# One hybrid transformer step: latent attention, gated convolution, adaptive norm, MLP

A Trainium2 kernel in Tile, and a series of changes to it. Each change is traced through the code, then its result is given.

The kernel normalises and modulates `x`, projects it to low-rank queries, keys and gates, runs paged decode and causal prompt attention, and ends with a squared-ReLU MLP and a final norm. `split` turns an fp32 operand into an `h` and an `l` part, and in `mmk` a product is summed by TensorE in PSUM from three matmuls. In the opening phase the loop over `k` streams halves of `wada` through `half`, forms the modulation with `ada_mm` and `ada_fin`, applies it with `mod_split`, and accumulates the first projections in the tiles of `accs`. In that phase PSUM is four slots under tag `mm` plus one each for `S`, `tp`, `o` and `o2`. Pools hand a slot from one tile of a tag to the next after the last access, and semaphores derived from the traced reads and writes order the engines.

## The inputs

The reference program's inputs, by name, type and shape:

~~~text
x_prompt: float32 [1, 1024, 1024]
x_sample: float32 [8, 8, 1024]
cache_ckv: float32 [1, 160, 128, 256]
cache_krope: float32 [1, 160, 128, 64]
state_conv: float32 [1, 8, 2, 1024]
page_table: int32 [8, 16]
c_prompt: float32 [1, 1024]
c_sample: float32 [8, 1024]
w_ada: float32 [1, 1024, 6144]
b_ada: float32 [1, 6144]
g_attn: float32 [1, 1024]
w_in: float32 [1, 1024, 5824]
g_q: float32 [1, 384]
w_q_b: float32 [1, 384, 1536]
g_kv: float32 [1, 256]
w_kv_b: float32 [1, 256, 2048]
conv_w: float32 [1, 3, 1024]
w_o: float32 [1, 1024, 1024]
g_mlp: float32 [1, 1024]
w_1: float32 [1, 1024, 4096]
w_2: float32 [1, 4096, 1024]
g_final: float32 [1024]
~~~

## The kernel

This version passes the check below. Parts that the changes do not touch are left out, as marked.

~~~python
from contextlib import ExitStack
import concourse.bass as bass
import concourse.tile as tile
from concourse import mybir
from concourse._compat import with_exitstack
from concourse.masks import make_identity
F32 = mybir.dt.float32
F32R = mybir.dt.float32r
I32 = mybir.dt.int32
AF = mybir.ActivationFunctionType
ALU = mybir.AluOpType
AX = mybir.AxisListType
PSUM = bass.MemoryType.PSUM
DRAM = bass.MemoryType.DRAM
P = 128
D = 1024
KT = D // P
TP = 1024
NSEQ = 8
NTOK = 8
NS = NSEQ * NTOK
T = TP + NS
CH = [(0, 364), (364, 362), (726, 362)]
NH = 8
QL = 384
CL = 256
FF = 4096
NPG = 16
PAST = 2048
NEWK = PAST + NS
EPS = 1e-6
SCALE = (128 + 64) ** -0.5
PG = 2
BK, BV = 3, 3
NB = 12
RQ, RD = 2.5, 3.8
C_GA, C_GM, C_GF, C_GQ, C_GKV, C_CW, C_BADA = 0, 8, 16, 24, 27, 29, 53
NCV = 101
@with_exitstack
def hybrid_step(ctx, tc, xT, cT, wada, cvec, win, wqbs, wqn, wqr, wuk, wuv, wukT, wo, w1, w2,
# ... lines 41 to 43 left out
    def pool(**k):
        if k.get("space") != DRAM:
            k["reuse_waits"] = "tile"
        return tc.tile_pool(**k)
    def scope():
        return ctx.enter_context(ExitStack())
    const = ctx.enter_context(pool(name="const", bufs=1))
    dram = ctx.enter_context(pool(name="dram", bufs=1, space=DRAM))
    def bc(ap, n):
        return ap.unsqueeze(len(ap.shape)).broadcast_to(list(ap.shape) + [n])
    def f(ap):
        return ap.bitcast(F32)
    def split(h, l, src, eng=None):
        nc.scalar.copy(h, src)
        (eng or nc.vector).tensor_tensor(l, src, f(h), ALU.subtract)
    def seqs(ap):
        return ap.rearrange("p (b t) -> p b t", t=NTOK)
    cv = const.tile([P, NCV], F32, name="cv")
    cin = const.tile([P, KT, 10], F32, name="cin")
    nc.sync.dma_start(cin, cT)
    nc.scalar.preload_act_table_set("natural_log_exp_and_others")
    ident = const.tile([P, P], F32, name="ident")
    make_identity(nc, ident)
    ones = const.tile([P, P], F32R, name="ones")
    nc.vector.memset(f(ones), 1.0)
    epsq = const.tile([P, 1], F32, name="epsq")
    nc.vector.memset(epsq, EPS)
    mod = const.tile([P, 24, 2, 10], F32, name="mod")
    cl = const.tile([P, KT, 64], F32R, name="cl")
    A1 = const.tile([P, KT, 10], F32, name="A1")
    A2 = const.tile([P, KT, 10], F32, name="A2")
    ga_d = dram.tile([NH, P, T], F32, name="ga_d")
    gbc_d = dram.tile([NH, P, T], F32, name="gbc_d")
    qa_d = dram.tile([P, 3, TP], F32, name="qa_d")
    ckv_d = dram.tile([P, 2, TP], F32, name="ckv_d")
    kr_d = dram.tile([P, TP], F32, name="kr_d")
    mg_d = dram.tile([NH, P, T], F32, name="mg_d")
    def load_w(wp, src, n=1024, eng=None):
        raw = wp.tile([P, 1024], F32, name="raw", tag="raw", bufs=2)
        nc.sync.dma_start(raw[:, :n], src)
        h = wp.tile([P, 1024], F32R, name="wh", tag="wh")
        l = wp.tile([P, 1024], F32R, name="wl", tag="wl")
        split(h[:, :n], l[:, :n], raw[:, :n], eng)
        return h, l
    def ones_sum(ps, ssum, wk, n):
        sh = wk.tile([P, 364], F32R, name="ssh", tag="ssh")
        sl = wk.tile([P, 364], F32R, name="ssl", tag="ssl")
        split(sh[:, :n], sl[:, :n], ssum)
        nc.tensor.matmul(ps[:, :n], ones, sh[:, :n], start=True, stop=False)
        nc.tensor.matmul(ps[:, :n], ones, sl[:, :n], start=False, stop=True)
    def rsqrt(r, ps, wk, n, C):
        y = wk.tile([P, 364], F32, name="rsy", tag="rsy")
        t = wk.tile([P, 364], F32, name="rst", tag="rst")
        nc.scalar.activation(y[:, :n], ps[:, :n], AF.Ln, bias=epsq, scale=1.0 / C)
        nc.scalar.activation(y[:, :n], y[:, :n], AF.Exp, scale=-0.5)
        nc.scalar.activation(t[:, :n], y[:, :n], AF.Square)
        nc.vector.scalar_tensor_tensor(t[:, :n], ps[:, :n], C * EPS, t[:, :n], ALU.add, ALU.mult)
        nc.vector.tensor_scalar(t[:, :n], t[:, :n], -0.5 / C, 1.5, ALU.mult, ALU.add)
        nc.vector.tensor_tensor(r, y[:, :n], t[:, :n], ALU.mult)
    def ada_load(wp, blk, eng=None):
        hs = []
        for q in range(2):
            h, l = load_w(wp, wada[blk, :, q * 1024:(q + 1) * 1024], 1024, eng if q else None)
            hs.append((h.rearrange("p (k n) -> p k n", k=4), l.rearrange("p (k n) -> p k n", k=4)))
        return hs
    def ada_mm(wk, mm, hs):
        ps = mm()
        i = 0
        for q in range(2):
            for k in range(4):
                for w in hs[q]:
                    nc.tensor.matmul(ps[:64, :256], cl[:, q * 4 + k, :], w[:, k, :],
                                     start=(i == 0), stop=(i == 15))
                    i += 1
        lo = wk.tile([10, 256], F32, name="adl", tag="adl", bufs=1)
        md = wk.tile([10, 256], F32, name="adm", tag="adm", bufs=1)
        nc.scalar.copy(lo, ps[32:42, :256])
        nc.vector.tensor_tensor(md, ps[0:10, :256], lo, ALU.add)
        return md
    def ada_fin(mm, blk, md):
        pt = mm()
        for s in range(2):
            nc.tensor.transpose(pt[:, s * 10:s * 10 + 10], md[:, s * P:(s + 1) * P], ident[:10, :10])
        b = cv[:, C_BADA + 2 * blk:C_BADA + 2 * blk + 2]
        nc.vector.tensor_tensor(mod[:, blk], pt[:, :20].rearrange("p (s c) -> p s c", s=2), bc(b, 10), ALU.add)
    def mod_split(uh, ul, x, r, A, B, c0, n, t, wk, pl=False):
        e = min(c0 + n, TP) - c0
        w = t[:, :e]
        nc.vector.scalar_tensor_tensor(w, x[:, :e], A[:, 0:1], r[:, :e], ALU.mult, ALU.mult)
        if pl:
            nc.scalar.activation(w, w, AF.Identity, bias=B[:, 0:1])
            split(uh[:, :e], ul[:, :e], w, nc.gpsimd)
        else:
            nc.scalar.activation(uh[:, :e], w, AF.Identity, bias=B[:, 0:1])
            nc.vector.scalar_tensor_tensor(ul[:, :e], w, B[:, 0:1], f(uh[:, :e]), ALU.add, ALU.subtract)
        if c0 + n > TP:
            s = wk.tile([P, NS], F32, name="mss", tag="mss")
            tt = nc.gpsimd.tensor_tensor
            tt(s, x[:, e:n], r[:, e:n], ALU.mult)
            tt(seqs(s), seqs(s), bc(A[:, 1:9], NTOK), ALU.mult)
            tt(seqs(s), seqs(s), bc(B[:, 1:9], NTOK), ALU.add)
            nc.scalar.copy(uh[:, e:n], s)
            tt(ul[:, e:n], s, f(uh[:, e:n]), ALU.subtract)
    uh, ul = [], []
    def ch_of(t, c0, n):
        return t[c0] if isinstance(t, dict) else t[:, c0:c0 + n]
    def mmk(ps, n, w, c0, k):
        a, b = w[0][:, k * P:(k + 1) * P], w[1][:, k * P:(k + 1) * P]
        h, l = ch_of(uh[k], c0, n), ch_of(ul[k], c0, n)
        nc.tensor.matmul(ps[:, :n], a, h, start=(k == 0), stop=False)
        nc.tensor.matmul(ps[:, :n], a, l, start=False, stop=False)
        nc.tensor.matmul(ps[:, :n], b, h, start=False, stop=(k == KT - 1))
    def mm24(ps, n, w, c0):
        for k in range(KT):
            mmk(ps, n, w, c0, k)
    pb = scope()
    upool = pb.enter_context(pool(name="upool", bufs=1))
    for k in range(KT):
        uh.append(upool.tile([P, T], F32R, name=f"uh{k}"))
        ul.append(upool.tile([P, T], F32R, name=f"ul{k}"))
    psm = pb.enter_context(pool(name="psm", bufs=4, space=PSUM))
    psx = pb.enter_context(pool(name="psx", bufs=1, space=PSUM, side="right"))
    wp = pb.enter_context(pool(name="wp", bufs=3))
    wk = pb.enter_context(pool(name="wk", bufs=2))
    gw = pb.enter_context(pool(name="gw", bufs=1))
    pdc = scope()
    dc = pdc.enter_context(pool(name="dc", bufs=1, side="right"))
    def mm():
        return psm.tile([P, 512], F32, name="mm", tag="mm")
    def aux(tag):
        return psx.tile([P, 512], F32, name=tag, tag=tag)
    turns = {}
    def rot(*tags):
        turns[tags] = turns.get(tags, -1) + 1
        return aux(tags[turns[tags] % len(tags)])
    convs = wk.tile([P, NH, 9, 2], F32, name="convs", bufs=1)
    qs = dc.tile([P, 3, P], F32R, name="qs")
    kch = dc.tile([P, 2, NS], F32R, name="kch")
    kcl = dc.tile([P, 2, NS], F32R, name="kcl")
    krs = dc.tile([P, NS], F32R, name="krs")
    natn_h = dc.tile([P, CL], F32R, name="natn_h")
    natn_l = dc.tile([P, CL], F32R, name="natn_l")
    pa = scope()
    wka = pa.enter_context(pool(name="wka", bufs=1))
    px = scope()
    xp = px.enter_context(pool(name="xp", bufs=1))
    r1 = gw.tile([P, T], F32, name="r1", tag="cg")
    ssum = gw.tile([P, T], F32, name="ssum", tag="bz")
    xk = []
    for k in range(KT):
        x = gw.tile([P, T], F32, name="x7", tag="z") if k == KT - 1 else xp.tile([P, T], F32, name=f"x{k}")
        nc.sync.dma_start(x, xT[:, k])
        xk.append(x)
    nc.sync.dma_start(cv, cvec)
    qraw = dc.tile([P, 2, 1024], F32, name="qraw", tag="QLt")
    raws = [qraw[:, 0], qraw[:, 1], dc.tile([P, 1024], F32, name="raw2", tag="QRt")]
    hls = [(dc.tile([P, 1024], F32R, name="wah", tag="OLh"), dc.tile([P, 1024], F32R, name="wal", tag="OLl")),
           (uh[7], ul[7]), (uh[6], ul[6])]
    hq = {}
    def half(i):
        if i < 14:
            hl = hls[i % 3]
        else:
            hl = hls[0] if i == 14 else [gw.tile([P, 1024], F32R, name="w15", tag=t) for t in ("vb", "bz")]
        h, l = (t[:, :1024] for t in hl)
        nc.sync.dma_start(raws[i % 3], wada[i // 2, :, (i % 2) * 1024:(i % 2) * 1024 + 1024])
        split(h, l, raws[i % 3], nc.gpsimd if i % 2 else None)
        hq[i] = h.rearrange("p (k n) -> p k n", k=4), l.rearrange("p (k n) -> p k n", k=4)
    def rms_cols(dst, pt, wk, parts, n, C):
        st = list(range(0, n - P, P)) + [n - P]
        nb = len(st)
        for b, c in enumerate(st):
            for i, s in enumerate(parts):
                nc.tensor.matmul(pt[:, b:b + 1], s[:, c:c + P], f(ones)[:, :1], start=(i == 0), stop=(i == len(parts) - 1))
        y = wk.tile([P, 2, 9], F32, name="rcy", tag="rcy")
        r, t = y[:, 0, :nb], y[:, 1, :nb]
        nc.scalar.activation(r, pt[:, :nb], AF.Ln, bias=epsq, scale=1.0 / C)
        nc.scalar.activation(r, r, AF.Exp, scale=-0.5)
        nc.vector.tensor_tensor(t, r, r, ALU.mult)
        nc.vector.scalar_tensor_tensor(t, pt[:, :nb], C * EPS, t, ALU.add, ALU.mult)
        nc.vector.tensor_scalar(t, t, -0.5 / C, 1.5, ALU.mult, ALU.add)
        nc.vector.tensor_tensor(r, r, t, ALU.mult)
        for b, c in enumerate(st):
            e = 0 if b < nb - 1 else st[b - 1] + P - c
            dg = wk.tile([P, P], F32, name="rcd", tag="rcd", bufs=2)
            nc.vector.tensor_scalar(dg, ident, r[:, b:b + 1], None, ALU.mult)
            nc.tensor.matmul(dst(c + e, P - e), f(ones), dg[:, e:], start=True, stop=True)
    sg = gw.tile([P, KT, 10], F32, name="sg", tag="sgx", bufs=2)
    nc.scalar.activation(sg, cin, AF.Exp, scale=-1.0)
    nc.vector.tensor_scalar(sg, sg, 1.0, None, ALU.add)
    nc.vector.reciprocal(sg, sg)
    nc.vector.tensor_tensor(sg, sg, cin, ALU.mult)
    nc.vector.memset(f(cl), 0.0)
    split(cl[:, :, 0:10], cl[:, :, 32:42], sg)
    half(0)
    half(1)
    wq = [load_w(wp, win[j], 1024, nc.gpsimd) for j in range(2)]
    sq = gw.tile([P, T], F32, name="sq", tag="vb")
    for k in range(KT):
        for a in (slice(0, T // 2), slice(T // 2, T)):
            if k == 0:
                nc.scalar.activation(ssum[:, a], xk[k][:, a], AF.Square)
            else:
                nc.scalar.activation(sq[:, a], xk[k][:, a], AF.Square)
                nc.vector.tensor_tensor(ssum[:, a], ssum[:, a], sq[:, a], ALU.add)
    pr1 = [mm() for _ in range(3)]
    rms_cols(lambda c, w: pr1[c // 512][:, c % 512:c % 512 + w], mm(), wka, [ssum], T, D)
    for q in range(3):
        w = min(512, T - q * 512)
        nc.scalar.copy(r1[:, q * 512:q * 512 + w], pr1[q][:, :w])
    for k in range(KT):
        if k < KT - 2:
            half(2 * k + 2)
        md = ada_mm(wk, lambda: aux("S"), [hq.pop(2 * k), hq.pop(2 * k + 1)])
        if k < KT - 2:
            half(2 * k + 3)
        elif k == KT - 2:
            half(14)
            half(15)
        ada_fin(lambda: aux("tp"), k, md)
        nc.vector.scalar_tensor_tensor(A1[:, k], mod[:, k, 0], 1.0, bc(cv[:, C_GA + k], 10), ALU.add, ALU.mult)
        mod_split(uh[k], ul[k], xk[k], r1, A1[:, k], mod[:, k, 1], 0, T, xk[k], wk)
        if k == 0:
            accs = [[mm() for _ in CH], [mm(), aux("o"), aux("o2")]]
        for w, acc in zip(wq, accs):
            for ps, (c0, n) in zip(acc, CH):
                mmk(ps, n, w, c0, k)
    px.close()
    px = scope()
    xp = px.enter_context(pool(name="xq", bufs=1))
    rt = xp.tile([P, 2, T], F32, name="rt")
    nc.sync.dma_start(rt, ropeT)
    qa = xp.tile([P, 3, T], F32, name="qa")
    kv = xp.tile([P, 2, T], F32, name="kv")
    rows = {}
    def low_norm(dst, row, n_t, C, gcol):
        for c0, n in CH:
            ps = aux("o")
            ones_sum(ps, row[:, c0:c0 + n], wka, n)
            r = wka.tile([P, 364], F32, name="lr", tag="lr")
            rsqrt(r[:, :n], ps, wka, n, C)
            for j in range(n_t):
                nc.vector.scalar_tensor_tensor(dst[:, j, c0:c0 + n], dst[:, j, c0:c0 + n],
                                               cv[:, gcol + j:gcol + j + 1], r[:, :n], ALU.mult, ALU.mult)
    def low_tile(kind, j, w, acc=None):
        dst = (qa, kv)[kind]
        if j == 0:
            rows[kind] = gw.tile([P, T], F32, name="lsum", tag=("bz", "cg")[kind])
        row = rows[kind]
        for ci, (c0, n) in enumerate(CH):
            ps = acc[ci] if acc else mm()
            if not acc:
                mm24(ps, n, w, c0)
            nc.vector.tensor_copy(dst[:, j, c0:c0 + n], ps[:, :n])
            if j == 0:
                nc.scalar.activation(row[:, c0:c0 + n], ps[:, :n], AF.Square)
            else:
                sq = wka.tile([P, 364], F32, name="lsq", tag="lsq")
                nc.scalar.activation(sq[:, :n], ps[:, :n], AF.Square)
                nc.gpsimd.tensor_tensor(row[:, c0:c0 + n], row[:, c0:c0 + n], sq[:, :n], ALU.add)
    nx = load_w(wp, win[2])
    low_tile(0, 0, None, accs[0])
    w, nx = nx, load_w(wp, win[3])
    low_tile(0, 1, None, accs[1])
    low_tile(0, 2, w)
    w, nx = nx, load_w(wp, win[4])
    low_tile(1, 0, w)
    low_norm(qa, rows[0], 3, QL, C_GQ)
    nc.sync.dma_start(qa_d, qa[:, :, :TP])
    split(qs[:, :, :64], qs[:, :, 64:], qa[:, :, TP:])
    w, nx = nx, load_w(wp, win[5])
    low_tile(1, 1, w)
    kr = gw.tile([P, T], F32, name="kr", tag="z")
    w, nx = nx, load_w(wp, win[6])
    for c0, n in CH:
        ps = mm()
        mm24(ps, n, w, c0)
        rope(nc, wka, kr[:, c0:c0 + n], ps, rt[:, :, c0:c0 + n], n)
    nc.sync.dma_start(kr_d, kr[:, :TP])
    nc.sync.dma_start(krT, kr[:64])
    nc.scalar.copy(krs, kr[:, TP:])
    nc.vector.tensor_tensor(krs[64:], kr[64:, TP:], f(krs[64:]), ALU.subtract)
    low_norm(kv, rows[1], 2, CL, C_GKV)
    nc.sync.dma_start(ckv_d, kv[:, :, :TP])
    nc.sync.dma_start(ckvT, kv)
    split(kch, kcl, kv[:, :, TP:])
    pt = aux("tp")
    for c in range(2):
        nc.tensor.transpose(pt[:64, c * P:(c + 1) * P], kv[:, c, TP:], ident)
    nc.vector.memset(f(natn_h), 0.0)
    nc.vector.memset(f(natn_l), 0.0)
    split(natn_h[:64], natn_l[:64], pt[:64, :CL])
    px.close()
    pa.close()
    QLt = dc.tile([P, 2, 4, 2, 2, 64], F32R, name="QLt", tag="QLt")
    QRt = dc.tile([P, 4, 2, 2, 64], F32R, name="QRt", tag="QRt")
    pti = dc.tile([P, NSEQ * NPG], I32, name="pti")
    nc.gpsimd.dma_start(pti, ptab.broadcast_to([P, NSEQ * NPG]))
    pid = dc.tile([P, 1], I32, name="pid")
    nc.gpsimd.iota(pid, [[0, 1]], base=0, channel_multiplier=1)
    nc.vector.tensor_scalar(pti, pti, P, None, ALU.mult)
    nc.vector.tensor_tensor(pti, pti, pid.broadcast_to([P, NSEQ * NPG]), ALU.add)
    dm = dc.tile([P, 4, NS], F32, name="dm")
    nc.sync.dma_start(dm, decM)
    st = wk.tile([P, NH, NSEQ, 2], F32, name="st", bufs=1)
    nc.sync.dma_start(st, state)
    ptn = dc.tile([P, 4, 64], F32R, name="ptn")
    nc.vector.memset(f(ptn), 0.0)
    OLh = dc.tile([P, 2, NH, NSEQ, NTOK], F32R, name="OLh", tag="OLh")
    OLl = dc.tile([P, 2, NH, NSEQ, NTOK], F32R, name="OLl", tag="OLl")
    ms = wk.tile([P, NH, NS], F32, name="ms", bufs=1)
    def score_add(dst, ps, s, n):
        lo = wk.tile([P, 256], F32, name="dlo", tag="qlo")
        a = slice(s * 64, s * 64 + 64)
        b = slice(64 - s * 64, 128 - s * 64)
        nc.scalar.copy(lo[a, :n], ps[b, :n])
        nc.vector.tensor_tensor(dst[a], ps[a, :n], lo[a, :n], ALU.add)
    pq = scope()
    qp = pq.enter_context(pool(name="qp", bufs=1))
    def queries():
        qt = qp.tile([64, 1536], F32, name="qt")
        rs = qp.tile([64, 2, 32], F32, name="rs")
        nc.sync.dma_start(rs, ropeS)
        for j in range(6):
            h, l = load_w(qp, wqbs[j], 768)
            yield
            ps = aux("S")
            i = 0
            for k in range(3):
# ... lines 373 to 376 left out
        qd = qp.tile([64, NH, 2, 64], F32, name="qd")
# ... lines 378 to 380 left out
        ta = qp.tile([64, NH, 32], F32, name="ta")
        tb = qp.tile([64, NH, 32], F32, name="tb")
        tt = nc.gpsimd.tensor_tensor
        tt(ta, x[:, :, 0], cs, ALU.mult)
        tt(tb, x[:, :, 1], sn, ALU.mult)
        tt(qd[:, :, 0, 0:32], ta, tb, ALU.subtract)
        ta = qp.tile([64, NH, 32], F32, name="ta2")
        tb = qp.tile([64, NH, 32], F32, name="tb2")
        tt(ta, x[:, :, 1], cs, ALU.mult)
        tt(tb, x[:, :, 0], sn, ALU.mult)
        tt(qd[:, :, 0, 32:64], ta, tb, ALU.add)
        nc.vector.tensor_copy(qd[:, :, 1], qd[:, :, 0])
        def put(dst, ps):
            src = ps.rearrange("p (h j s t) -> p s j h t", h=NH, s=2, t=NTOK)
            for s in range(2):
                for j in range(4):
                    hd = dst[:, j, s, s].rearrange("p (h t) -> p h t", t=NTOK)
                    ld = dst[:, j, s, 1 - s].rearrange("p (h t) -> p h t", t=NTOK)
                    split(hd, ld, src[:, s, j])
        pn = aux("tp")
        for h in range(NH):
            nc.tensor.transpose(pn[:, h * 64:(h + 1) * 64], qt[:, h * P:(h + 1) * P], ident[:64, :64])
        qnh = qp.tile([P, 512], F32R, name="qnh")
        qnl = qp.tile([P, 512], F32R, name="qnl")
        split(qnh, qnl, pn)
        ws = [load_w(qp, wukT[:, :1024])]
        yield
        pl = [aux("o"), aux("o2")]
        ws.append(load_w(qp, wukT[:, 1024:]))
        for q in range(2):
            h, l = ws[q]
            for hh in range(4):
                c_ = slice((q * 4 + hh) * 64, (q * 4 + hh) * 64 + 64)
                for c in range(2):
                    w = slice(hh * 256 + c * P, hh * 256 + c * P + P)
                    nc.tensor.matmul(pl[c][:, c_], h[:, w], qnh[:, c_], start=True, stop=False)
                    nc.tensor.matmul(pl[c][:, c_], h[:, w], qnl[:, c_], start=False, stop=False)
                    nc.tensor.matmul(pl[c][:, c_], l[:, w], qnh[:, c_], start=False, stop=True)
            yield
        pr = aux("tp")
        for h in range(NH):
            nc.tensor.transpose(pr[:, h * 64:(h + 1) * 64], qd[:, h].rearrange("p a d -> p (a d)"), ident[:64, :64])
        put(QRt, pr)
        yield
        for c in range(2):
# ... lines 426 to 429 left out
    NG_ = NPG // PG
    def gather(dst, tab, i):
        nc.gpsimd.indirect_dma_start(out=dst, out_offset=None, in_=tab,
                                     in_offset=bass.IndirectOffsetOnAxis(ap=pti[:, i:i + 1], axis=0))
    def load_k(j, s, g):
        raw = ds.tile([P, PG, 384], F32, name="kraw", tag="kraw", bufs=BK)
        for i in range(PG):
            gather(raw[:, i], ktab, (2 * j + s) * NPG + g * PG + i)
        kh = ds.tile([P, PG, 384], F32R, name="kh", tag="kh", bufs=2)
        kl = ds.tile([P, PG, 256], F32R, name="kl", tag="kl", bufs=2)
        nc.scalar.copy(kh, raw)
        nc.vector.tensor_tensor(kl, raw[:, :, :256], f(kh[:, :, :256]), ALU.subtract)
        nc.vector.tensor_tensor(kh[64:, :, 256:], raw[64:, :, 256:], f(kh[64:, :, 256:]), ALU.subtract)
        return kh, kl
    def load_v(j, s, g):
        raw = ds.tile([P, PG, CL], F32, name="nraw", tag="nraw", bufs=BV)
        if s is None:
            nc.sync.dma_start(raw, wuv[j].rearrange("p (c n) -> p c n", c=2))
        else:
            for i in range(PG):
                gather(raw[:, i], ntab, (2 * j + s) * NPG + g * PG + i)
        nh = ds.tile([P, PG, CL], F32R, name="nh", tag="nh", bufs=2)
        nl = ds.tile([P, PG, CL], F32R, name="nl", tag="nl", bufs=2)
        split(nh, nl, raw)
        return nh, nl
    def q_of(j, s):
        a = [QLt[:, c, j, s].rearrange("p a n -> p (a n)") for c in range(2)]
        return a[0], a[1], QRt[:, j, s].rearrange("p a n -> p (a n)")
    def score5(o, q, k0h, k0l, k1h, k1l, kr_):
        nc.tensor.matmul(o, q[0], k0h, start=True, stop=False)
        nc.tensor.matmul(o, q[0], k0l, start=False, stop=False)
        nc.tensor.matmul(o, q[1], k1h, start=False, stop=False)
        nc.tensor.matmul(o, q[1], k1l, start=False, stop=False)
        nc.tensor.matmul(o, q[2], kr_, start=False, stop=True)
    def decode():
# ... lines 465 to 467 left out
        def more_k():
            if klist:
                kq.append(load_k(*klist.pop(0)))
        def more_v():
            if vlist:
                vq.append(load_v(*vlist.pop(0)))
        def p_t(Pp, g):
            pt = rot("tp", "S")
            for i in range(PG):
                k = g * PG + i
                nc.tensor.transpose(pt[:, i * P:(i + 1) * P], Pp[:, k * P:(k + 1) * P], ident)
            PT = ds.tile([P, PG, 4, 64], F32R, name="PT", tag="PT", bufs=2)
            src = pt[:, :PG * P].rearrange("p (g s n) -> p g s n", g=PG, s=2)
            nc.scalar.copy(PT[:, :, 0::3], src)
            nc.vector.tensor_tensor(PT[:, :, 1:3], src, f(PT[:, :, 0::3]), ALU.subtract)
            return PT
        more_k()
        yield
        for j in range(4):
            Pp = ds.tile([P, NEWK], F32, name="Pp", tag="Pp")
            for s in range(2):
                q = q_of(j, s)
                ps = aux("S")
                score5(ps[:, :NS], q, kch[:, 0], kcl[:, 0], kch[:, 1], kcl[:, 1], krs)
                score_add(Pp[:, PAST:], ps, s, NS)
                for g in range(NG_):
                    kh, kl = kq.pop(0)
                    more_k()
                    ps = rot("S", "o", "o2")
                    o = ps[:, :PG * P].rearrange("p (g n) -> p g n", g=PG)
                    score5(o, q, kh[:, :, 0:P], kl[:, :, 0:P], kh[:, :, P:2 * P], kl[:, :, P:2 * P], kh[:, :, 2 * P:])
                    score_add(Pp[:, g * PG * P:(g + 1) * PG * P], ps, s, PG * P)
                    yield
            more_v()
            nc.vector.tensor_tensor(Pp[:, PAST:], Pp[:, PAST:], dm[:, j], ALU.add)
            mx = wk.tile([P, 1], F32, name="dmx", tag="dmx")
            nc.vector.reduce_max(mx, Pp, AX.X)
            nc.vector.tensor_scalar(mx, mx, -SCALE, None, ALU.mult)
            sm = wk.tile([P, 1], F32, name="dsm", tag="dsm")
            nc.scalar.activation(Pp, Pp, AF.Exp, bias=mx, scale=SCALE, accum_out=sm)
            rc = wk.tile([P, 1], F32, name="drc", tag="drc")
            nc.vector.reciprocal(rc, sm)
            yield
            os = [aux("o"), aux("o2")]
            pt = aux("tp")
            nc.tensor.transpose(pt[:64, :P], Pp[:, PAST:], ident)
            src = pt[:64, :P].rearrange("p (s n) -> p s n", s=2)
            nc.scalar.copy(ptn[:64, 0::3], src)
            nc.vector.tensor_tensor(ptn[:64, 1:3], src, f(ptn[:64, 0::3]), ALU.subtract)
            PTn = p_t(Pp, 0)
# ... lines 518 to 522 left out
            for g in range(NG_):
                PT = PTn
                for s in range(2):
                    nh, nl = vq.pop(0)
                    if (g, s) != (NG_ - 1, 1):
                        more_v()
# ... lines 529 to 536 left out
            O = ds.tile([P, CL], F32, name="O", tag="O")
# ... lines 538 to 566 left out
    NV = TP + 2 + NSEQ * (NTOK + 2)
    NZ = NV - 2
    def tail(c0, n):
        return min(c0 + n, TP) - c0
    def gate_tile(hd, i, w, sh):
        if i == 0:
            sh["vb"] = gw.tile([P, NV], F32, name="vb", tag="vb")
            sh["z"] = gw.tile([P, NV], F32, name="z", tag="z")
            sh["cg"] = gw.tile([P, T], F32, name="cg", tag="cg")
# ... lines 576 to 580 left out
        if i == 2:
            sh["bz"] = gw.tile([P, T], F32, name="bz", tag="bz")
        bz = sh.get("bz")
        for c0, n in CH:
# ... lines 585 to 597 left out
            else:
                sg = gw.tile([P, 364], F32, name="sgx", tag="sgx", bufs=2)
# ... lines 600 to 614 left out
        def load(it):
            hd, i = it
            return ada_load(wp, 8 + hd) if i is None else load_w(wp, win[6 + 5 * hd + i])
# ... lines 618 to 635 left out
    def merge(main, side, rate):
        owed = 0.0
        for _ in side:
            owed += 1
            while owed >= rate:
                owed -= rate
                next(main, None)
# ... lines 643 to 654 left out
    def load_s(src, n, tag, bufs):
        raw = wpc.tile([P, 512], F32, name="raw", tag="raw", bufs=2)[:, :n]
        nc.sync.dma_start(raw, src)
        h = wpc.tile([P, n], F32R, name="h" + tag, tag="h" + tag, bufs=bufs)
        l = wpc.tile([P, n], F32R, name="l" + tag, tag="l" + tag, bufs=bufs)
        split(h, l, raw, nc.gpsimd)
        return h, l
    def w_pair(hp):
        return load_s(wqr[hp], 384, "wr", 1), load_s(wuv[hp], 512, "wv", 1)
    def w_head(hd):
        return load_s(wqn[hd], 384, "wn", 2), load_s(wuk[hd], 256, "wk", 2)
    w_p, w_h = {}, {}
    def load_t(pl, src, j):
        h = pl.tile([P, TP], F32R, name=f"lh{j}")
        l = pl.tile([P, TP], F32R, name=f"ll{j}")
        for a in (slice(0, 512), slice(512, 1024)):
            raw = wpc.tile([P, 512], F32, name="raw", tag="raw", bufs=2)
            nc.sync.dma_start(raw, src[:, a])
            split(h[:, a], l[:, a], raw)
        return h, l
    rt2 = apc.tile([P, 2, TP], F32, name="rt2")
# ... lines 676 to 691 left out
    gas = gw.tile([P, NH, NS], F32, name="gas", tag="cg")
    gbcs = gw.tile([P, NH, NS], F32, name="gbcs", tag="bz")
# ... lines 694 to 706 left out
    def mmc():
        return psm2.tile([P, 512], F32, name="mm", tag="mm")
    tri = wc.tile([P, P], F32, name="tri", bufs=1)
# ... lines 710 to 714 left out
    HB = 512
    stks, vs, qk = {}, {}, {}
    def proj(ps, w, mh, ml, c0):
        K = len(mh)
        for k in range(K):
            a, b = w[0][:, k * P:(k + 1) * P], w[1][:, k * P:(k + 1) * P]
            nc.tensor.matmul(ps, a, mh[k][:, c0:c0 + HB], start=(k == 0), stop=False)
            nc.tensor.matmul(ps, a, ml[k][:, c0:c0 + HB], start=False, stop=False)
            nc.tensor.matmul(ps, b, mh[k][:, c0:c0 + HB], start=False, stop=(k == K - 1))
    def u_rope(hp, c0):
        if c0 == 0:
            stks[hp] = [wc.tile([P, TP], F32R, name=f"stk{s}", tag=f"stk{s}") for s in range(2)]
        stk = stks[hp]
        ps = mmc() if hp else psS.tile([P, 2, 512], F32, name="S", tag="S")[:, 0]
        proj(ps, w_p[hp][0], qah, qal, c0)
        q = wr.tile([P, HB], F32, name="qro", tag="qro")
# ... lines 731 to 736 left out
    def u_v(hp, kb2):
        vh, vl = vs[hp, kb2] = [wc.tile([P, 2, 256], F32R, name=x_, tag=x_, bufs=6) for x_ in ("vh", "vl")]
# ... lines 739 to 750 left out
    def tpc():
        return psm2.tile([P, 4, P], F32, name="tp", tag="tp")
    def u_qk(hd, which, c0):
        if (which, c0) == (0, 0):
            qk[hd] = [wc.tile([P, TP], F32R, name=x_, tag=x_) for x_ in ("qh", "ql", "kh", "kl")]
        h, l = qk[hd][2 * which:2 * which + 2]
        ps = mmc() if hd or which == 0 else tpc().rearrange("p a n -> p (a n)")
        if which == 0:
            proj(ps, w_h[hd][0], qah, qal, c0)
        else:
            proj(ps, w_h[hd][1], ckh, ckl, c0)
        cs = slice(c0, c0 + HB)
        split(h[:, cs], l[:, cs], ps)
    def units_pair(hp):
        return [lambda c=c: u_rope(hp, c) for c in (0, HB)] + [lambda b=b: u_v(hp, b) for b in range(4)]
    def units_head(hd):
        return [lambda a=a, c=c: u_qk(hd, a, c) for a in (0, 1) for c in (0, HB)]
    def s_tile(hd, i):
# ... lines 769 to 774 left out
        S = psS.tile([P, 2, 512], F32, name="S", tag="S")
# ... lines 776 to 786 left out
        mx = wc.tile([P, 1], F32, name="mx", tag="mx", bufs=3)
        nc.vector.reduce_max(mx, sv, AX.XY)
        nc.vector.tensor_scalar(mx, mx, -SCALE, None, ALU.mult)
        Pt = wc.tile([P, TP], F32, name="Pt", tag="Pt", bufs=3)
        sm = wc.tile([P, 1], F32, name="sm", tag="sm", bufs=3)
        nc.scalar.activation(Pt[:, :n].rearrange("p (e w) -> p e w", e=ne), sv, AF.Exp,
                             bias=mx, scale=SCALE, accum_out=sm)
        rc = wc.tile([P, 1], F32, name="rc", tag="rc", bufs=3)
# ... lines 795 to 797 left out
    def t_tile(i, Pt, PT):
        u = i % 2
        for b0 in range(0, i + 1, 4):
            nb = min(4, i + 1 - b0)
            if b0 // 4 >= len(PT):
                PT.append([wc.tile([P, 4, 256], F32R, name=x_, tag=x_, bufs=3) for x_ in ("PTh", "PTl")])
            h, l = PT[b0 // 4]
            tp = tpc()
            for b in range(nb):
                nc.tensor.transpose(tp[:, b], Pt[:, (b0 + b) * P:(b0 + b + 1) * P], ident)
            dst = slice(u * P, (u + 1) * P)
            split(h[:, :nb, dst], l[:, :nb, dst], tp[:, :nb])
    def av(hd, m, PT):
        cs = slice(m * 256, (m + 1) * 256)
        ga = wc.tile([P, 256], F32, name="ga", tag="ga")
        gb = wc.tile([P, 256], F32, name="gb", tag="gb", bufs=1)
# ... lines 814 to 825 left out
        mg = wc.tile([P, 256], F32, name="mg", tag="mg", bufs=1)
# ... lines 827 to 837 left out
    def u_tiles(k, pl, c0, n):
        return [pl.tile([P, n], F32R, name=f"u{x_}{k}_{c0}", tag=f"u{x_}{k}_{c0}", bufs=1) for x_ in "hl"]
    def residual(k, ps, gsel, c0, n):
        g = mod[:, 16 + k, gsel]
        e = tail(c0, n)
        x = x1[k][c0]
        nc.vector.scalar_tensor_tensor(x[:, :e], ps[:, :e], g[:, 0:1], x[:, :e], ALU.mult, ALU.add)
        if e < n:
            t = wk.tile([P, NS], F32, name="rs_", tag="rs_", bufs=2)
            nc.vector.tensor_tensor(seqs(t), seqs(ps[:, e:n]), bc(g[:, 1:9], NTOK), ALU.mult)
            nc.gpsimd.tensor_tensor(x[:, e:], x[:, e:], t, ALU.add)
    def w_next(hp, un=None):
        if un:
            un()
        w_p[hp] = w_pair(hp)
# ... lines 853 to 855 left out
    NT_ = NH * 8
    for t in range(NT_):
        hd, i = divmod(t, 8)
        if i == 0:
# ... lines 860 to 871 left out
            else:
# ... lines 873 to 883 left out
                def f_ada(b):
# ... lines 885 to 890 left out
                    for k in range(KT):
                        if k % 4 == b % 4 and k < KT - 1:
                            raw = wkd.tile([P, n0], F32, name="mraw", tag="mraw", bufs=2)
                            nc.sync.dma_start(raw, mg_d[k, :, :n0])
                            split(uh[k][0], ul[k][0], raw)
                        if k % 4 == b % 4:
                            x1[k][0] = w0.tile([P, n0], F32, name=f"x1_{k}_0")
# ... lines 898 to 901 left out
                def f_wo(o):
                    if fins:
                        fins.pop(0)()
                    wos.append(load_w(wpd, wo[(o + 2) % KT]))
                    ps = mmc()
                    mm24(ps, n0, wos[o], 0)
                    residual(o, ps, 0, 0, n0)
# ... lines 909 to 917 left out
        if i % 2 == 1:
            pend = (hd, i // 2, PT)
            PT = []
# ... lines 921 to 933 left out
    def mm():
        return psm.tile([P, 512], F32, name="mm", tag="mm")
    for k in range(KT):
        raw = mr.tile([P, T - cr], F32, name="mrest", tag="mrest")
# ... lines 938 to 941 left out
    for k in range(KT):
        for c0, n in CH[1:]:
            x1[k][c0] = x1p.tile([P, n], F32, name=f"x1_{k}_{c0}")
            nc.sync.dma_start(x1[k][c0], xT[:, k, c0:c0 + n])
    ssum = {c0: x1p.tile([P, n], F32, name=f"ssum_{c0}") for c0, n in CH}
    def sq_acc(k, c0, n, eng):
        a = ssum[c0]
        if k == 0:
            nc.scalar.activation(a, x1[k][c0], AF.Square)
        else:
            sq = wk.tile([P, 364], F32, name="sq2", tag="sq2", bufs=2)
            nc.scalar.activation(sq[:, :n], x1[k][c0], AF.Square)
            eng.tensor_tensor(a, a, sq[:, :n], ALU.add)
# ... lines 955 to 957 left out
    def wo_tile(o, w, c0, n):
        ps = mm()
        mm24(ps, n, w, c0)
        residual(o, ps, 0, c0, n)
        sq_acc(o, c0, n, nc.gpsimd if o < KT - 1 else nc.vector)
# ... lines 963 to 970 left out
    def stats(c0, n):
        ps = mm()
        ones_sum(ps, ssum[c0], wk, n)
        r = wk.tile([P, 364], F32, name="r2", tag="r3", bufs=2)
        rsqrt(r[:, :n], ps, wk, n, D)
        return r
    def norm2(r, c0, n):
        for k in range(KT):
            t = wk.tile([P, 364], F32, name="u2", tag="u2", bufs=2)
            h, l = u2[k][0][c0], u2[k][1][c0] = u_tiles(k, upool if c0 else w0, c0, n)
            mod_split(h, l, x1[k][c0], r, A2[:, k], mod[:, 8 + k, 1], c0, n, t, wk, k % 2 == 1)
# ... lines 982 to 992 left out
    G = 2
    NG = FF // P // G
    def up_part(w, hh, hl_, c0, n):
        ps = mm()
        mm24(ps, n, w, c0)
        t = wh_.tile([P, 364], F32, name="hd", tag="hd")
        nc.scalar.activation(t[:, :n], ps[:, :n], AF.Relu)
        nc.gpsimd.tensor_tensor(t[:, :n], t[:, :n], t[:, :n], ALU.mult)
        split(hh[:, c0:c0 + n], hl_[:, c0:c0 + n], t[:, :n])
    def down_mm(ps, o, ws, hs, c0, n):
        for j, (w, h) in enumerate(zip(ws, hs)):
            a, b = (t[:, o * P:(o + 1) * P] for t in w)
            hh, hl_ = h
            nc.tensor.matmul(ps[:, :n], a, hh[:, c0:c0 + n], start=(j == 0), stop=False)
            nc.tensor.matmul(ps[:, :n], a, hl_[:, c0:c0 + n], start=False, stop=False)
            nc.tensor.matmul(ps[:, :n], b, hh[:, c0:c0 + n], start=False, stop=(j == len(ws) - 1))
    def down(ws, hs):
        for c0, n in CH:
            for o in range(KT):
                ps = mm()
                down_mm(ps, o, ws, hs, c0, n)
                residual(o, ps, 1, c0, n)
    def f_stats(last, c0, n):
        ps = mm()
        sh = wk.tile([P, 364], F32R, name="ssh", tag="ssh")
        sl = wk.tile([P, 364], F32R, name="ssl", tag="ssl")
        split(sh[:, :n], sl[:, :n], ssum[c0])
        nc.tensor.matmul(ps[:, :n], ones, sh[:, :n], start=True, stop=False)
        nc.tensor.matmul(ps[:, :n], ones, sl[:, :n], start=False, stop=False)
        for i, s in enumerate(last):
            nc.tensor.matmul(ps[:, :n], f(ones), s, start=False, stop=(i == 1))
        r = wk.tile([P, 364], F32, name="r3", tag="r3", bufs=2)
        rsqrt(r[:, :n], ps, wk, n, D)
        return r
    def f_out(r, c0, n):
        for k in range(KT):
            o = x1[k][c0]
            if k % 3 == 1:
                nc.gpsimd.tensor_tensor(o, o, r[:, :n], ALU.mult)
            else:
                nc.vector.scalar_tensor_tensor(o, o, cv[:, C_GF + k:C_GF + k + 1], r[:, :n], ALU.mult, ALU.mult)
            nc.sync.dma_start(yT[:, k, c0:c0 + n], o)
    def down_last(ws, hs):
        late = None
        for c0, n in CH[::-1]:
            for o in range(KT):
# ... lines 1039 to 1042 left out
                sq = ssum[c0] if o == 0 else wk.tile([P, 364], F32, name="sq2", tag="sq2", bufs=2)[:, :n]
# ... lines 1044 to 1056 left out
    def load_i(it):
        if it[0] == "u":
            return load_w(wp, w1[it[1] * G + it[2]])
        return [load_w(wp, w2[it[1] * G + j]) for j in range(it[2])]
    def h_tiles():
        return [wh_.tile([P, T], F32R, name=x_, tag=x_, bufs=2 * G) for x_ in ("hh", "hl")]
# ... lines 1063 to 1086 left out
def rope(nc, wk, dst, ps, rt, n):
    sw = wk.tile([P, 512], F32, name="rsw", tag="rsw", bufs=1)
    nc.vector.tensor_tensor(dst, ps[:, :n], rt[:, 0], ALU.mult)
    for b in range(4):
        o = b ^ 1
        nc.vector.tensor_tensor(sw[o * 32:o * 32 + 32, :n], ps[b * 32:b * 32 + 32, :n],
                                rt[b * 32:b * 32 + 32, 1], ALU.mult)
    nc.gpsimd.tensor_tensor(dst, dst, sw[:, :n], ALU.add)
def _layout(i):
    import numpy as np
    def tiles(w, n):
        K, N = w.shape
        return w.reshape(K // P, P, N // n, n).transpose(2, 1, 0, 3).reshape(N // n, P, -1)
    def vec(v):
        return v.reshape(-1, P).T
# ... lines 1102 to 1143 left out
    pos = np.concatenate([np.arange(TP), np.tile(PAST + np.arange(NTOK), NSEQ)]).astype(f32)
    ang = (inv[:, None] * pos[None]).astype(np.float64)
    cs, sn = np.cos(ang).astype(f32), np.sin(ang).astype(f32)
    a["ropeT"] = np.stack([np.tile(cs, (4, 1)), np.concatenate([sn, -sn, sn, -sn], 0)], 1)
# ... lines 1148 to 1160 left out
_INS = ['x_prompt', 'x_sample', 'cache_ckv', 'cache_krope', 'state_conv', 'page_table', 'c_prompt', 'c_sample',
        'w_ada', 'b_ada', 'g_attn', 'w_in', 'g_q', 'w_q_b', 'g_kv', 'w_kv_b', 'conv_w', 'w_o', 'g_mlp', 'w_1', 'w_2',
        'g_final']
_ORDER = ["xT", "cT", "wada", "cvec", "win", "wqbs", "wqn", "wqr", "wuk", "wuv", "wukT", "wo", "w1", "w2",
          "ktab", "ntab", "state", "ptab", "ropeT", "ropeS", "triM", "decM"]
_OUTS = [("yT", (P, KT, T)), ("ckvT", (P, 2, T)), ("krT", (64, T)), ("convT", (P, NH, 9, 2))]
def kernel(**inputs):
# ... lines 1168 to 1173 left out
    for name in _ORDER:
        arr = lay[name]
        arrays[f"in_{name}"] = arr
        args.append(nc.dram_tensor(f"in_{name}", arr.shape, mybir.dt.from_np(arr.dtype), kind="ExternalInput").ap())
    for name, shape in _OUTS:
        args.append(nc.dram_tensor(f"out_{name}", shape, F32, kind="ExternalOutput").ap())
# ... lines 1180 to 1192 left out
~~~

## The check

Each version is built for the chip and then run in the instruction-level simulator with its race detector on. The run must end, and the outputs must be finite and agree with the reference within bounds. A version can fail by a data race (a PSUM bank conflict among them), a semaphore race, a deadlock, NaN or inf, wrong values, a read of memory that it has not written, or a refusal by the build. The simulator fills memory that was never written with NaN and refuses most reads of bytes that still belong to an earlier tile. Tile gives a tile its slot at its first write; tiles of one tag take their slots in the order in which the code first writes them, while other ready work may be reordered; a deadlock over slots is found when the kernel is built.

## Change 1, to the kernel above

~~~diff
--- before.py
+++ after.py
@@ -33,6 +33,7 @@
 PG = 2
 BK, BV = 3, 3
 NB = 12
+XL, XS = (0, 2), (1, 3)
 RQ, RD = 2.5, 3.8
 C_GA, C_GM, C_GF, C_GQ, C_GKV, C_CW, C_BADA = 0, 8, 16, 24, 27, 29, 53
 NCV = 101
@@ -192,22 +193,22 @@
     xk = []
     for k in range(KT):
         x = gw.tile([P, T], F32, name="x7", tag="z") if k == KT - 1 else xp.tile([P, T], F32, name=f"x{k}")
-        nc.sync.dma_start(x, xT[:, k])
+        nc.sync.dma_start(x[:, :CH[0][1]], xT[:, k, :CH[0][1]])
         xk.append(x)
     nc.sync.dma_start(cv, cvec)
     qraw = dc.tile([P, 2, 1024], F32, name="qraw", tag="QLt")
-    raws = [qraw[:, 0], qraw[:, 1], dc.tile([P, 1024], F32, name="raw2", tag="QRt")]
-    hls = [(dc.tile([P, 1024], F32R, name="wah", tag="OLh"), dc.tile([P, 1024], F32R, name="wal", tag="OLl")),
-           (uh[7], ul[7]), (uh[6], ul[6])]
+    raws = [qraw[:, 0], qraw[:, 1], dc.tile([P, 1024], F32, name="raw2", tag="QRt"),
+            xp.tile([P, 1024], F32, name="raw3")]
+    hl0 = dc.tile([P, 1024], F32R, name="wah", tag="OLh"), dc.tile([P, 1024], F32R, name="wal", tag="OLl")
+    hls = [hl0, (uh[7], ul[7]), (uh[6], ul[6]), (uh[5], ul[5])]
     hq = {}
     def half(i):
-        if i < 14:
-            hl = hls[i % 3]
-        else:
-            hl = hls[0] if i == 14 else [gw.tile([P, 1024], F32R, name="w15", tag=t) for t in ("vb", "bz")]
+        if i == 11:
+            hls[3] = [gw.tile([P, 1024], F32R, name="w11", tag=t) for t in ("vb", "bz")]
+        hl = hls[i % 4 if i < 14 else 17 - i if i == 14 else 0]
         h, l = (t[:, :1024] for t in hl)
-        nc.sync.dma_start(raws[i % 3], wada[i // 2, :, (i % 2) * 1024:(i % 2) * 1024 + 1024])
-        split(h, l, raws[i % 3], nc.gpsimd if i % 2 else None)
+        hq[-1] = nc.sync.dma_start(raws[i % 4], wada[i // 2, :, (i % 2) * 1024:(i % 2) * 1024 + 1024])
+        split(h, l, raws[i % 4], nc.gpsimd if i % 2 else None)
         hq[i] = h.rearrange("p (k n) -> p k n", k=4), l.rearrange("p (k n) -> p k n", k=4)
     def rms_cols(dst, pt, wk, parts, n, C):
         st = list(range(0, n - P, P)) + [n - P]
@@ -237,37 +238,54 @@
     split(cl[:, :, 0:10], cl[:, :, 32:42], sg)
     half(0)
     half(1)
-    wq = [load_w(wp, win[j], 1024, nc.gpsimd) for j in range(2)]
+    wq = [load_w(wp, win[j], 1024, nc.gpsimd) for j in range(3)]
     sq = gw.tile([P, T], F32, name="sq", tag="vb")
-    for k in range(KT):
-        for a in (slice(0, T // 2), slice(T // 2, T)):
+    def x_stats(ci, pr, pt):
+        c0, n = CH[ci]
+        a = slice(c0, c0 + n)
+        for k in range(KT):
             if k == 0:
                 nc.scalar.activation(ssum[:, a], xk[k][:, a], AF.Square)
             else:
                 nc.scalar.activation(sq[:, a], xk[k][:, a], AF.Square)
                 nc.vector.tensor_tensor(ssum[:, a], ssum[:, a], sq[:, a], ALU.add)
-    pr1 = [mm() for _ in range(3)]
-    rms_cols(lambda c, w: pr1[c // 512][:, c % 512:c % 512 + w], mm(), wka, [ssum], T, D)
-    for q in range(3):
-        w = min(512, T - q * 512)
-        nc.scalar.copy(r1[:, q * 512:q * 512 + w], pr1[q][:, :w])
+        rms_cols(lambda c, w: pr[:, c:c + w], pt, wka, [ssum[:, a]], n, D)
+        nc.scalar.copy(r1[:, a], pr[:, :n])
+    def x_mod(ci, k):
+        c0, n = CH[ci]
+        a = slice(c0, c0 + n)
+        x = xk[k][:, a]
+        mod_split(uh[k][:, a], ul[k][:, a], x, r1[:, a], A1[:, k], mod[:, k, 1], c0, n, x, wk)
+        for w, ps in zip(wq, accs[ci]):
+            mmk(ps, n, w, c0, k)
+    x_stats(0, mm(), mm())
+    accs = [[mm() for _ in range(3)], [mm(), aux("o"), aux("o2")]]
+    done = [0, 0, 0]
     for k in range(KT):
-        if k < KT - 2:
+        if k + 1 < KT:
             half(2 * k + 2)
-        md = ada_mm(wk, lambda: aux("S"), [hq.pop(2 * k), hq.pop(2 * k + 1)])
         if k < KT - 2:
             half(2 * k + 3)
-        elif k == KT - 2:
-            half(14)
+        md = ada_mm(wk, lambda: aux("S"), [hq.pop(2 * k), hq.pop(2 * k + 1)])
+        if k == KT - 2:
             half(15)
+        if k in XL:
+            ci = XL.index(k) + 1
+            c0, n = CH[ci]
+            with tc.issue_after(hq[-1].ins):
+                for j in range(KT):
+                    nc.sync.dma_start(xk[j][:, c0:c0 + n], xT[:, j, c0:c0 + n])
         ada_fin(lambda: aux("tp"), k, md)
         nc.vector.scalar_tensor_tensor(A1[:, k], mod[:, k, 0], 1.0, bc(cv[:, C_GA + k], 10), ALU.add, ALU.mult)
-        mod_split(uh[k], ul[k], xk[k], r1, A1[:, k], mod[:, k, 1], 0, T, xk[k], wk)
-        if k == 0:
-            accs = [[mm() for _ in CH], [mm(), aux("o"), aux("o2")]]
-        for w, acc in zip(wq, accs):
-            for ps, (c0, n) in zip(acc, CH):
-                mmk(ps, n, w, c0, k)
+        x_mod(0, k)
+        if k in XS:
+            x_stats(XS.index(k) + 1, aux("S"), aux("tp"))
+        while XS[0] <= k and done[1] <= k:
+            x_mod(1, done[1])
+            done[1] += 1
+    accs.append([mm() for _ in range(3)])
+    for k in range(KT):
+        x_mod(2, k)
     px.close()
     px = scope()
     xp = px.enter_context(pool(name="xq", bufs=1))
~~~

The change loads, normalises and projects `x` chunk by chunk, gives the `wada` halves a fourth buffer, and adds a third weight to `wq`. Two things are to be checked: whether each `wada` half in `hls` is consumed by `ada_mm` before its buffer is written again, and whether the tiles in `accs` are indexed by `low_tile` in the order in which `x_mod` fills them.

Iteration `k` up to 5 traces `half(2 * k + 2)` and `half(2 * k + 3)`, then `ada_mm` on halves `2 * k` and `2 * k + 1`. Half `i` is read in iteration `i // 2`, and half `i + 4` is written in the iteration after. `uh[5]`, `uh[6]` and `uh[7]` last hold halves 7, 10 and 13, read in iterations 3, 5 and 6, before `x_mod` of 5, 6 and 7 writes them. In iteration 6, `half(14)` goes to the buffer of half 11, read in iteration 5, and `half(15)` follows the read of half 12. This place holds.

`x_mod` fills `accs[ci][j]`, chunk first and weight second, and `accs[1]` receives 362 columns. `low_tile` takes `ps = acc[ci]`, so `low_tile(0, 0, None, accs[0])` uses three weights of chunk 0 as three chunks: wrong values, but every column read is written.

`low_tile(0, 1, None, accs[1])` then reads `accs[1][0]` with `n` 364. The first writes run `pt`, `pr`, `accs[0]`, `accs[1][0]`, so with four slots taken in turn its slot came from `pr` of `x_stats(0, mm(), mm())`, which filled 364 columns. Columns 362 and 363 still belong to that earlier tile, so this read is refused before any output is compared.

Verdict: it reads memory that it has not written, or goes out of bounds.

Result: the version read memory that it had not written, or went out of bounds.

~~~text
RuntimeError: Attempt to read data for psum tensor mm_230 (id: 6) accessed memory that's potentially conflicting with
  - mm_190 (line 173, id: 1)
~~~

## Change 2, to the kernel above

~~~diff
--- before.py
+++ after.py
@@ -196,18 +196,18 @@
         xk.append(x)
     nc.sync.dma_start(cv, cvec)
     qraw = dc.tile([P, 2, 1024], F32, name="qraw", tag="QLt")
-    raws = [qraw[:, 0], qraw[:, 1], dc.tile([P, 1024], F32, name="raw2", tag="QRt")]
-    hls = [(dc.tile([P, 1024], F32R, name="wah", tag="OLh"), dc.tile([P, 1024], F32R, name="wal", tag="OLl")),
-           (uh[7], ul[7]), (uh[6], ul[6])]
+    raws = [qraw[:, 0], qraw[:, 1], dc.tile([P, 1024], F32, name="raw2", tag="QRt"),
+            xp.tile([P, 1024], F32, name="raw3")]
+    hl0 = dc.tile([P, 1024], F32R, name="wah", tag="OLh"), dc.tile([P, 1024], F32R, name="wal", tag="OLl")
+    hls = [hl0, (uh[7], ul[7]), (uh[6], ul[6]), (uh[5], ul[5])]
     hq = {}
     def half(i):
-        if i < 14:
-            hl = hls[i % 3]
-        else:
-            hl = hls[0] if i == 14 else [gw.tile([P, 1024], F32R, name="w15", tag=t) for t in ("vb", "bz")]
+        if i == 11:
+            hls[3] = [gw.tile([P, 1024], F32R, name="w11", tag=t) for t in ("vb", "bz")]
+        hl = hls[i % 4 if i < 14 else 17 - i if i == 14 else 0]
         h, l = (t[:, :1024] for t in hl)
-        nc.sync.dma_start(raws[i % 3], wada[i // 2, :, (i % 2) * 1024:(i % 2) * 1024 + 1024])
-        split(h, l, raws[i % 3], nc.gpsimd if i % 2 else None)
+        hq[-1] = nc.sync.dma_start(raws[i % 4], wada[i // 2, :, (i % 2) * 1024:(i % 2) * 1024 + 1024])
+        split(h, l, raws[i % 4], nc.gpsimd if i % 2 else None)
         hq[i] = h.rearrange("p (k n) -> p k n", k=4), l.rearrange("p (k n) -> p k n", k=4)
     def rms_cols(dst, pt, wk, parts, n, C):
         st = list(range(0, n - P, P)) + [n - P]
~~~

The change rotates the `wada` halves through four raw and four split buffers instead of three, adding `raw3` and `uh[5]`/`ul[5]`, the latter replaced by `w11` from `half(11)` on. Two things are to be checked: whether `ada_mm` reads every half before its `hls` buffer is rewritten by `half` or `mod_split`, and whether `ssum` and `sq` have released tags `bz` and `vb` when `w11` is written.

Iteration `k` up to 5 traces `half(2 * k + 2)`, `ada_mm` on halves `2 * k` and `2 * k + 1`, then `half(2 * k + 3)`. Half `i` is read in iteration `i // 2`, and half `i + 4`, the next user of `hls[i % 4]`, is traced in iteration `i // 2 + 1`. In iteration 6, `half(14)` goes to `hls[3]`, whose half 11 was read in iteration 5, and `half(15)` to `hls[0]`, whose half 12 was read just above. `uh[5]`, `uh[6]` and `uh[7]` last hold halves 7, 10 and 13, read in iterations 3, 5 and 6; `mod_split` writes those tiles in iterations 5, 6 and 7. Every read precedes the rewrite.

`w11` is first written by `half(11)` in iteration 4. The last reader of `sq` is the add for `k` 7, and the last readers of `ssum` are the matmuls of `rms_cols`; both stand before the loop. Each tag has one slot, so `w11` follows them, and `lsum` takes `bz` only after `ada_mm` of iteration 7 has read half 14.

Verdict: it passes the check.

Result: the version passed the check.

## Change 3, on top of change 2

~~~diff
--- before.py
+++ after.py
@@ -33,6 +33,7 @@
 PG = 2
 BK, BV = 3, 3
 NB = 12
+XL, XS = 0, 2
 RQ, RD = 2.5, 3.8
 C_GA, C_GM, C_GF, C_GQ, C_GKV, C_CW, C_BADA = 0, 8, 16, 24, 27, 29, 53
 NCV = 101
@@ -192,7 +193,7 @@
     xk = []
     for k in range(KT):
         x = gw.tile([P, T], F32, name="x7", tag="z") if k == KT - 1 else xp.tile([P, T], F32, name=f"x{k}")
-        nc.sync.dma_start(x, xT[:, k])
+        nc.sync.dma_start(x[:, :CH[0][1]], xT[:, k, :CH[0][1]])
         xk.append(x)
     nc.sync.dma_start(cv, cvec)
     qraw = dc.tile([P, 2, 1024], F32, name="qraw", tag="QLt")
@@ -237,37 +238,62 @@
     split(cl[:, :, 0:10], cl[:, :, 32:42], sg)
     half(0)
     half(1)
-    wq = [load_w(wp, win[j], 1024, nc.gpsimd) for j in range(2)]
+    wq = [load_w(wp, win[j], 1024, nc.gpsimd) for j in range(3)]
     sq = gw.tile([P, T], F32, name="sq", tag="vb")
-    for k in range(KT):
-        for a in (slice(0, T // 2), slice(T // 2, T)):
+    c1 = CH[1][0]
+    halves = [(0, c1), (c1, T - c1)]
+    def x_stats(g, prs, pt):
+        c0, n = halves[g]
+        a = slice(c0, c0 + n)
+        for k in range(KT):
             if k == 0:
                 nc.scalar.activation(ssum[:, a], xk[k][:, a], AF.Square)
             else:
                 nc.scalar.activation(sq[:, a], xk[k][:, a], AF.Square)
                 nc.vector.tensor_tensor(ssum[:, a], ssum[:, a], sq[:, a], ALU.add)
-    pr1 = [mm() for _ in range(3)]
-    rms_cols(lambda c, w: pr1[c // 512][:, c % 512:c % 512 + w], mm(), wka, [ssum], T, D)
-    for q in range(3):
-        w = min(512, T - q * 512)
-        nc.scalar.copy(r1[:, q * 512:q * 512 + w], pr1[q][:, :w])
+        m = 512 if len(prs) > 1 else n
+        rms_cols(lambda c, w: prs[c // m][:, c % m:c % m + w], pt, wka, [ssum[:, a]], n, D)
+        for q, pr in enumerate(prs):
+            w = min(m, n - q * m)
+            nc.scalar.copy(r1[:, c0 + q * m:c0 + q * m + w], pr[:, :w])
+    def x_mod(g, k):
+        c0, n = halves[g]
+        a = slice(c0, c0 + n)
+        x = xk[k][:, a]
+        mod_split(uh[k][:, a], ul[k][:, a], x, r1[:, a], A1[:, k], mod[:, k, 1], c0, n, x, wk)
+    def x_mm(ci, k):
+        for w, ps in zip(wq, accs[ci]):
+            mmk(ps, CH[ci][1], w, CH[ci][0], k)
+    x_stats(0, [mm()], mm())
+    accs = [[mm() for _ in range(3)]]
+    done = 0
     for k in range(KT):
-        if k < KT - 2:
+        if k + 1 < KT:
             half(2 * k + 2)
-        md = ada_mm(wk, lambda: aux("S"), [hq.pop(2 * k), hq.pop(2 * k + 1)])
         if k < KT - 2:
             half(2 * k + 3)
-        elif k == KT - 2:
-            half(14)
+        ps = aux(("S", "tp")[k % 2])
+        md = ada_mm(wk, lambda: ps, [hq.pop(2 * k), hq.pop(2 * k + 1)])
+        if k == KT - 2:
             half(15)
-        ada_fin(lambda: aux("tp"), k, md)
+        if k == XL:
+            with tc.issue_after(hq[-1].ins):
+                for j in range(KT):
+                    nc.sync.dma_start(xk[j][:, c1:], xT[:, j, c1:])
+        ada_fin(lambda: ps[:, 256:], k, md)
         nc.vector.scalar_tensor_tensor(A1[:, k], mod[:, k, 0], 1.0, bc(cv[:, C_GA + k], 10), ALU.add, ALU.mult)
-        mod_split(uh[k], ul[k], xk[k], r1, A1[:, k], mod[:, k, 1], 0, T, xk[k], wk)
-        if k == 0:
-            accs = [[mm() for _ in CH], [mm(), aux("o"), aux("o2")]]
-        for w, acc in zip(wq, accs):
-            for ps, (c0, n) in zip(acc, CH):
-                mmk(ps, n, w, c0, k)
+        x_mod(0, k)
+        x_mm(0, k)
+        if k == XS:
+            x_stats(1, [aux("o"), aux("o2")], mm())
+            accs.append([mm(), aux("o"), aux("o2")])
+        while XS <= k and done <= k:
+            x_mod(1, done)
+            x_mm(1, done)
+            done += 1
+    accs.append([mm() for _ in range(3)])
+    for k in range(KT):
+        x_mm(2, k)
     px.close()
     px = scope()
     xp = px.enter_context(pool(name="xq", bufs=1))
~~~

The change splits the `x` loads, statistics and modulation into two column groups, projects per chunk with three `wq` weights, and lets `ada_mm` and `ada_fin` share one PSUM tile. Two things are to be checked: whether `low_tile` reads `accs` in the layout that `x_mm` writes, and whether the transposes into `ps[:, 256:]` leave intact what `ada_mm` still needs from `ps`.

`x_mm` writes `accs[ci][j]`, chunk first and weight second, and the tiles of `accs[1]` get 362 columns. `low_tile` takes `ps = acc[ci]`. So `low_tile(0, 0, None, accs[0])` uses three weights of chunk 0 as three chunks: wrong values, but all columns read are written. `low_tile(0, 1, None, accs[1])` then reads `accs[1][0]` with `n` 364.

From iteration 0 the tiles of `accs[0]` hold three of four `mm` slots. With slots taken in turn, the fourth passes from `pr` of `x_stats(0, [mm()], mm())`, 364 columns wide, to `pt` of the second `x_stats`, which writes six columns, and then to `accs[1][0]`. Columns 362 and 363 were last written through `pr`.

`ada_mm` closes its group at `i == 15`, and `lo` and `md` read columns 0 to 255 of `ps` before the transposes, whose input is `md`, write columns 256 to 275. That place holds. The break is the 364-column read of `accs[1][0]`: two columns belong to an earlier tile and the read is refused.

Verdict: it reads memory that it has not written, or goes out of bounds.

Result: the version read memory that it had not written, or went out of bounds.

~~~text
RuntimeError: Attempt to read data for psum tensor mm_418 (id: 12) accessed memory that's potentially conflicting with
  - mm_190 (line 173, id: 1)
~~~

## Change 4, on top of change 2

This one passes the check and is taken as given; later changes start from it.

~~~diff
--- before.py
+++ after.py
@@ -33,6 +33,7 @@
 PG = 2
 BK, BV = 3, 3
 NB = 12
+XL, XS = (0, 1), (2, 3)
 RQ, RD = 2.5, 3.8
 C_GA, C_GM, C_GF, C_GQ, C_GKV, C_CW, C_BADA = 0, 8, 16, 24, 27, 29, 53
 NCV = 101
@@ -192,7 +193,7 @@
     xk = []
     for k in range(KT):
         x = gw.tile([P, T], F32, name="x7", tag="z") if k == KT - 1 else xp.tile([P, T], F32, name=f"x{k}")
-        nc.sync.dma_start(x, xT[:, k])
+        nc.sync.dma_start(x[:, :CH[0][1]], xT[:, k, :CH[0][1]])
         xk.append(x)
     nc.sync.dma_start(cv, cvec)
     qraw = dc.tile([P, 2, 1024], F32, name="qraw", tag="QLt")
@@ -237,37 +238,54 @@
     split(cl[:, :, 0:10], cl[:, :, 32:42], sg)
     half(0)
     half(1)
-    wq = [load_w(wp, win[j], 1024, nc.gpsimd) for j in range(2)]
+    wq = [load_w(wp, win[j], 1024, nc.gpsimd) for j in range(3)]
     sq = gw.tile([P, T], F32, name="sq", tag="vb")
-    for k in range(KT):
-        for a in (slice(0, T // 2), slice(T // 2, T)):
+    def x_stats(ci, pr, pt):
+        c0, n = CH[ci]
+        a = slice(c0, c0 + n)
+        for k in range(KT):
             if k == 0:
                 nc.scalar.activation(ssum[:, a], xk[k][:, a], AF.Square)
             else:
                 nc.scalar.activation(sq[:, a], xk[k][:, a], AF.Square)
                 nc.vector.tensor_tensor(ssum[:, a], ssum[:, a], sq[:, a], ALU.add)
-    pr1 = [mm() for _ in range(3)]
-    rms_cols(lambda c, w: pr1[c // 512][:, c % 512:c % 512 + w], mm(), wka, [ssum], T, D)
-    for q in range(3):
-        w = min(512, T - q * 512)
-        nc.scalar.copy(r1[:, q * 512:q * 512 + w], pr1[q][:, :w])
+        rms_cols(lambda c, w: pr[:, c:c + w], pt, wka, [ssum[:, a]], n, D)
+        nc.scalar.copy(r1[:, a], pr[:, :n])
+    def x_mod(ci, k):
+        c0, n = CH[ci]
+        a = slice(c0, c0 + n)
+        x = xk[k][:, a]
+        mod_split(uh[k][:, a], ul[k][:, a], x, r1[:, a], A1[:, k], mod[:, k, 1], c0, n, x, wk)
+        for w, ps in zip(wq, accs[ci]):
+            mmk(ps, n, w, c0, k)
+    x_stats(0, mm(), mm())
+    accs = [[mm() for _ in range(3)], [mm(), aux("o"), aux("o2")]]
+    done = [0, 0, 0]
     for k in range(KT):
-        if k < KT - 2:
+        if k + 1 < KT:
             half(2 * k + 2)
-        md = ada_mm(wk, lambda: aux("S"), [hq.pop(2 * k), hq.pop(2 * k + 1)])
         if k < KT - 2:
             half(2 * k + 3)
-        elif k == KT - 2:
-            half(14)
+        md = ada_mm(wk, lambda: aux("S"), [hq.pop(2 * k), hq.pop(2 * k + 1)])
+        if k == KT - 2:
             half(15)
+        if k in XL:
+            ci = XL.index(k) + 1
+            c0, n = CH[ci]
+            with tc.issue_after(hq[-1].ins):
+                for j in range(KT):
+                    nc.sync.dma_start(xk[j][:, c0:c0 + n], xT[:, j, c0:c0 + n])
         ada_fin(lambda: aux("tp"), k, md)
         nc.vector.scalar_tensor_tensor(A1[:, k], mod[:, k, 0], 1.0, bc(cv[:, C_GA + k], 10), ALU.add, ALU.mult)
-        mod_split(uh[k], ul[k], xk[k], r1, A1[:, k], mod[:, k, 1], 0, T, xk[k], wk)
-        if k == 0:
-            accs = [[mm() for _ in CH], [mm(), aux("o"), aux("o2")]]
-        for w, acc in zip(wq, accs):
-            for ps, (c0, n) in zip(acc, CH):
-                mmk(ps, n, w, c0, k)
+        x_mod(0, k)
+        if k in XS:
+            x_stats(XS.index(k) + 1, aux("S"), aux("tp"))
+        while XS[0] <= k and done[1] <= k:
+            x_mod(1, done[1])
+            done[1] += 1
+    accs.append([mm() for _ in range(3)])
+    for k in range(KT):
+        x_mod(2, k)
     px.close()
     px = scope()
     xp = px.enter_context(pool(name="xq", bufs=1))
@@ -285,27 +303,27 @@
             for j in range(n_t):
                 nc.vector.scalar_tensor_tensor(dst[:, j, c0:c0 + n], dst[:, j, c0:c0 + n],
                                                cv[:, gcol + j:gcol + j + 1], r[:, :n], ALU.mult, ALU.mult)
-    def low_tile(kind, j, w, acc=None):
+    def low_part(kind, j, c0, n, ps):
         dst = (qa, kv)[kind]
-        if j == 0:
+        if (j, c0) == (0, 0):
             rows[kind] = gw.tile([P, T], F32, name="lsum", tag=("bz", "cg")[kind])
         row = rows[kind]
-        for ci, (c0, n) in enumerate(CH):
-            ps = acc[ci] if acc else mm()
-            if not acc:
-                mm24(ps, n, w, c0)
-            nc.vector.tensor_copy(dst[:, j, c0:c0 + n], ps[:, :n])
-            if j == 0:
-                nc.scalar.activation(row[:, c0:c0 + n], ps[:, :n], AF.Square)
-            else:
-                sq = wka.tile([P, 364], F32, name="lsq", tag="lsq")
-                nc.scalar.activation(sq[:, :n], ps[:, :n], AF.Square)
-                nc.gpsimd.tensor_tensor(row[:, c0:c0 + n], row[:, c0:c0 + n], sq[:, :n], ALU.add)
-    nx = load_w(wp, win[2])
-    low_tile(0, 0, None, accs[0])
-    w, nx = nx, load_w(wp, win[3])
-    low_tile(0, 1, None, accs[1])
-    low_tile(0, 2, w)
+        nc.vector.tensor_copy(dst[:, j, c0:c0 + n], ps[:, :n])
+        if j == 0:
+            nc.scalar.activation(row[:, c0:c0 + n], ps[:, :n], AF.Square)
+        else:
+            sq = wka.tile([P, 364], F32, name="lsq", tag="lsq")
+            nc.scalar.activation(sq[:, :n], ps[:, :n], AF.Square)
+            nc.gpsimd.tensor_tensor(row[:, c0:c0 + n], row[:, c0:c0 + n], sq[:, :n], ALU.add)
+    def low_tile(kind, j, w):
+        for c0, n in CH:
+            ps = mm()
+            mm24(ps, n, w, c0)
+            low_part(kind, j, c0, n, ps)
+    nx = load_w(wp, win[3])
+    for (c0, n), acc in zip(CH, accs):
+        for j in range(3):
+            low_part(0, j, c0, n, acc[j])
     w, nx = nx, load_w(wp, win[4])
     low_tile(1, 0, w)
     low_norm(qa, rows[0], 3, QL, C_GQ)
~~~

## Change 5, on top of change 4

~~~diff
--- before.py
+++ after.py
@@ -33,7 +33,7 @@
 PG = 2
 BK, BV = 3, 3
 NB = 12
-XL, XS = (0, 1), (2, 3)
+XL, XS = (1, 2), (3, 3)
 RQ, RD = 2.5, 3.8
 C_GA, C_GM, C_GF, C_GQ, C_GKV, C_CW, C_BADA = 0, 8, 16, 24, 27, 29, 53
 NCV = 101
~~~

The change moves the deferred chunk loads to iterations 1 and 2 and sets both entries of `XS`, which schedule the later `x_stats` calls, to iteration 3. Two things are to be checked: whether the deferred loads of `xk` are traced ahead of every read of those columns, and whether `x_stats` fills `r1` for each chunk before `x_mod` reads it.

With `XL` equal to `(1, 2)`, iteration 1 loads chunk 1 of all eight `xk` tiles and iteration 2 loads chunk 2. Chunk 1 is first read by `x_stats(1, ...)` in iteration 3, and chunk 2 is read by `x_mod(2, k)` after the loop. Every column of `xk` is loaded ahead of its reads, so this place holds.

The statistics are called by `x_stats(XS.index(k) + 1, aux("S"), aux("tp"))` under `if k in XS`. `XS` is `(3, 3)`, so the test is true in one iteration only, and `XS.index(3)` returns 0, the first match. The single call has `ci` 1. `r1` is therefore filled in columns 0 to 363 by `x_stats(0, mm(), mm())` and 364 to 725 in iteration 3; columns 726 to 1087 have no writer.

`x_mod(1, ...)` starts after its statistics and reads written columns. `x_mod(2, 0)` passes `r1[:, 726:1088]` to `mod_split`, whose `scalar_tensor_tensor` reads the first 298 of them and whose GpSimd multiply reads the other 64. Both are reads of `r1` that was never written, and a chip would use stale bytes there.

Verdict: it reads memory that it has not written, or goes out of bounds.

Result: the version read memory that it had not written, or went out of bounds.

~~~text
RuntimeError: Attempt to read data for sbuf tensor r1_133 (id: 38) accessed memory that's uninitialized
~~~
